# A change to a kernel

A Trainium2 kernel in Tile. Each change is traced through the code before it is run; then its result is given, and at the end why.

## The inputs

From the reference program:

~~~python
D_MODEL = 2048
BATCH = 1
SEQ = 256
DEPTH = 2
MIX_WIDTH = D_MODEL
N_MLSTM_HEADS = 4
MLSTM_HEAD_DIM = MIX_WIDTH // 2 // N_MLSTM_HEADS
MLSTM_WIDTH = N_MLSTM_HEADS * MLSTM_HEAD_DIM
N_RET_HEADS = 4
RET_HEAD_DIM = MIX_WIDTH // 2 // N_RET_HEADS
RET_WIDTH = N_RET_HEADS * RET_HEAD_DIM
CONV_WIDTH = 4
GATE_SOFTCAP = 15.0
CHUNK = 128
ROPE_BASE = 10000.0
EVEN_IN_WIDTH = 4 * MLSTM_WIDTH + 2 * N_MLSTM_HEADS + 4 * RET_WIDTH
N_ATTN_HEADS = 16
ATTN_HEAD_DIM = MIX_WIDTH // N_ATTN_HEADS
N_IDX_HEADS = 16
IDX_HEAD_DIM = 64
MAX_TOPK = 256
Q_BLOCK = 128
ODD_IN_WIDTH = (N_ATTN_HEADS * ATTN_HEAD_DIM + 2 * ATTN_HEAD_DIM
                + N_IDX_HEADS * IDX_HEAD_DIM + IDX_HEAD_DIM + N_IDX_HEADS)
REL_BUCKETS = 32
REL_MAX_DISTANCE = 128
D_FF = 4 * D_MODEL
N_EVEN = (DEPTH + 1) // 2
N_ODD = DEPTH // 2
EPS = 1e-6
kernel_name = "hybrid_mlstm_retention_dsa_trunk"
_drawn_inputs = setup_inputs
def setup_inputs(seed: int = 0) -> dict:
    key = jax.random.key(seed)
    ks = jax.random.split(key, 20)
    f32 = jnp.float32
    nrm = lambda k, shp: jax.random.normal(k, shp, f32)
    gate_b = jnp.concatenate([
        0.1 * nrm(ks[10], (N_EVEN, N_MLSTM_HEADS)),
        jnp.linspace(3.0, 6.0, N_MLSTM_HEADS, dtype=f32)[None, :] + 0.1 * nrm(ks[11], (N_EVEN, N_MLSTM_HEADS)),
    ], axis=-1)
    return {
        "x": nrm(ks[0], (BATCH, SEQ, D_MODEL)),
        "c": nrm(ks[1], (BATCH, D_MODEL)),
        "ada_w": nrm(ks[2], (DEPTH, D_MODEL, 6 * D_MODEL)) * D_MODEL ** -0.5,
        "ada_b": 0.01 * nrm(ks[3], (DEPTH, 6 * D_MODEL)),
        "norm1_g": 1.0 + 0.02 * nrm(ks[4], (DEPTH, D_MODEL)),
        "norm2_g": 1.0 + 0.02 * nrm(ks[5], (DEPTH, D_MODEL)),
        "mlp_w1": nrm(ks[6], (DEPTH, D_MODEL, D_FF)) * D_MODEL ** -0.5,
        "mlp_w2": nrm(ks[7], (DEPTH, D_FF, D_MODEL)) * D_FF ** -0.5,
        "even_w_in": nrm(ks[8], (N_EVEN, D_MODEL, EVEN_IN_WIDTH)) * D_MODEL ** -0.5,
        "even_conv_w": nrm(ks[9], (N_EVEN, CONV_WIDTH, 2 * MLSTM_WIDTH)) * CONV_WIDTH ** -0.5,
        "even_gate_b": gate_b,
        "even_head_norm_g": 1.0 + 0.02 * nrm(ks[12], (N_EVEN, N_MLSTM_HEADS + N_RET_HEADS, MLSTM_HEAD_DIM)),
        "even_w_out": nrm(ks[13], (N_EVEN, MIX_WIDTH, D_MODEL)) * MIX_WIDTH ** -0.5,
        "odd_w_in": nrm(ks[14], (N_ODD, D_MODEL, ODD_IN_WIDTH)) * D_MODEL ** -0.5,
        "odd_q_norm_g": 1.0 + 0.02 * nrm(ks[15], (N_ODD, ATTN_HEAD_DIM)),
        "odd_k_norm_g": 1.0 + 0.02 * nrm(ks[16], (N_ODD, ATTN_HEAD_DIM)),
        "odd_w_out": nrm(ks[17], (N_ODD, MIX_WIDTH, D_MODEL)) * MIX_WIDTH ** -0.5,
        "rel_bias": 0.5 * nrm(ks[18], (REL_BUCKETS, N_ATTN_HEADS)),
    }
def setup_inputs(seed=0):
    import zlib
    import numpy as np
    out = dict(_drawn_inputs(seed))
    spreads = {}
    factors = {'norm1_g': 3.724,
     'even_head_norm_g': 6.058,
     'odd_q_norm_g': 8.0,
     'odd_k_norm_g': 8.0,
     'rel_bias': 4.139}
    for name, (base, spread) in spreads.items():
        noise = np.random.default_rng([zlib.crc32(name.encode()), seed]).standard_normal(out[name].shape)
        drawn = base * np.exp(spread * noise) if base else spread * noise
        out[name] = __import__('jax').numpy.asarray(drawn.astype(out[name].dtype))
    for name, factor in factors.items():
        out[name] = (out[name] * factor).astype(out[name].dtype)
    return out
~~~

## The kernel

This version passes the check below. Parts that the changes do not touch are left out, as marked.

~~~python
import math
from contextlib import ExitStack
import numpy as np
import concourse.bass as bass
import concourse.tile as tile
from concourse import mybir
from concourse._compat import with_exitstack
F32 = mybir.dt.float32
F32R = mybir.dt.float32r
I32 = mybir.dt.int32
AF = mybir.ActivationFunctionType
OP = mybir.AluOpType
AX = mybir.AxisListType
PSUM = bass.MemoryType.PSUM
DRAM = bass.MemoryType.DRAM
P = 128
T = 256
D = 2048
KT = D // P
DFF = 8192
EPS = 1e-6
NEG = -3.0e38
TAKEN = -3.4e38
# ... lines 24 to 28 left out
def _cuts(d):
    out, o = {}, 0
    for n, w in d.items():
        out[n] = (o, w)
        o += w
    return out, o
# ... lines 35 to 68 left out
def bcast(ap, n):
    a = [list(s) for s in ap.ap]
    return bass.AP(tensor=ap.tensor, offset=ap.offset, ap=[a[0], [0, n]] + a[1:])
def back(ap):
    a = [list(s) for s in ap.ap]
    return bass.AP(tensor=ap.tensor, offset=ap.offset + a[1][1] - 1, ap=[a[0], [-1, a[1][1]]])
@with_exitstack
def tile_trunk(ctx: ExitStack, tc: tile.TileContext, io, out):
    nc = tc.nc
    V, S, G, PE, SP = nc.vector, nc.scalar, nc.gpsimd, nc.tensor, nc.sync
    keep = ctx.enter_context(tc.tile_pool(name="keep", bufs=1))
    hsp = ctx.enter_context(tc.tile_pool(name="hsp", bufs=18))
    wp = ctx.enter_context(tc.tile_pool(name="wp", bufs=3))
    tmp = ctx.enter_context(tc.tile_pool(name="tmp", bufs=3))
    small = ctx.enter_context(tc.tile_pool(name="small", bufs=4))
    lin = ctx.enter_context(tc.tile_pool(name="lin", bufs=4, space=PSUM))
    mix = ctx.enter_context(tc.tile_pool(name="mix", bufs=1, space=PSUM))
    dram = ctx.enter_context(tc.tile_pool(name="dram", bufs=1, space=DRAM))
    free = [0, 1, 2, 3]
    def bank(which=None):
        if which is None:
            which = free.pop(0)
            free.append(which)
        return mix.tile([P, 512], F32, tag=f"M{which}", name=f"M{which}")
    def lbank():
        return lin.tile([P, 512], F32, tag="L", name="L")
    def sums(n):
        return [lbank() if i < 4 else bank(i - 4) for i in range(n)]
    def mm(o, a, b, start=True, stop=True):
        PE.matmul(o, a, b, start=start, stop=stop, skip_group_check=True)
    c0o, c0w = _cuts(_C0)
    c0 = keep.tile([P, c0w], F32, name="c0")
    SP.dma_start(c0, io["c0"])
    ident, ones = c0[:, 0:128], c0[:, 128:256]
    one1 = c0[:, 128:129]
    epsc = keep.tile([P, 1], F32, name="epsc")
    V.memset(epsc, EPS)
    adab = io["ada_b"].rearrange("l (r p) -> l r p", p=P)
    prm = keep.tile([P, 384], F32, name="prm")
    x = io["x"][0]
    xT = keep.tile([P, KT, T], F32, name="xT")
    mod = [keep.tile([P, 96], F32, name=f"mod{l}") for l in range(2)]
    acol = keep.tile([P, 2, 2, KT], F32, name="acol")
    cond = keep.tile([P, KT], F32, name="cond")
    rows_of = [
        [(adab[0], 96), (io["c"][0].rearrange("(r p) -> r p", p=P), 16),
         (io["even_head_norm_g"][0].rearrange("h (r p) -> (h r) p", p=P), 16)],
        [(adab[1], 96), (io["norm1_g"][0].rearrange("(r p) -> r p", p=P), 16),
         (io["norm2_g"][0].rearrange("(r p) -> r p", p=P), 16)],
        [(io["norm1_g"][1].rearrange("(r p) -> r p", p=P), 16),
         (io["norm2_g"][1].rearrange("(r p) -> r p", p=P), 16),
         (io["even_conv_w"][0].rearrange("j (r p) -> (j r) p", p=P), 64),
         (io["odd_q_norm_g"], 1), (io["odd_k_norm_g"], 1)],
    ]
    def load_rows(i):
        r = tmp.tile([P, P], F32, tag="rows", bufs=3, name="rows")
        o = 0
        for ap, n in rows_of[i]:
            SP.dma_start(r[o:o + n, :], ap)
            o += n
        return r, o
    def put_rows(i, r, n):
        b = bank()
        PE.transpose(b[:, 0:n], r[0:n, :], ident[0:n, 0:n])
        V.tensor_copy(prm[:, i * 128:i * 128 + n], b[:, 0:n])
    bada = [prm[:, 0:96], prm[:, 128:224]]
# ... lines 135 to 139 left out
    def newton(y, v, a):
        V.tensor_tensor(a, y, y, op=OP.mult)
        V.scalar_tensor_tensor(a, a, -0.5, v, op0=OP.mult, op1=OP.mult)
        V.scalar_tensor_tensor(y, a, 1.5, y, op0=OP.add, op1=OP.mult)
    def rsqrt(y, v, n):
        a = small.tile([P, 16], F32, tag="rs_a", name="rs_a")[:, :n]
        V.tensor_scalar(y.bitcast(I32), v.bitcast(I32), 1, None, op0=OP.logical_shift_right)
        V.tensor_scalar(y.bitcast(I32), y.bitcast(I32), -1, 0x5F3759DF, op0=OP.mult, op1=OP.add)
        for _ in range(3):
            newton(y, v, a)
    def st(n, tag):
        return small.tile([P, 16], F32, tag=tag, name=tag)[:, :n]
    def spread(cols, which=None):
        dg = tmp.tile([P, T], F32, tag="diag", bufs=2, name="diag")
        for t in range(2):
            V.tensor_scalar(dg[:, t * P:(t + 1) * P], ident, cols[:, t:t + 1], None, op0=OP.mult)
        b = bank(which)
        mm(b[:, 0:T], ones, dg)
        return b[:, 0:T]
    def hs_tile():
        return hsp.tile([P, 2 * T], F32R, tag="hs", name="hs")
    def split_to_hs(src):
        h = hs_tile()
        S.copy(h[:, 0:T], src)
        V.tensor_tensor(h[:, T:2 * T], src, h[:, 0:T].bitcast(F32), op=OP.subtract)
        return h
    def wsplit(raw, n):
        wh = wp.tile([P, 1024], F32R, tag="wh", name="wh")
        wl = wp.tile([P, 1024], F32R, tag="wl", name="wl")
        with tc.high_priority(offset=60):
            S.copy(wh[:, :n], raw[:, :n])
            V.tensor_tensor(wl[:, :n], raw[:, :n], wh[:, :n].bitcast(F32), op=OP.subtract)
        return wh, wl
    def wload(W, k0, kper, cols):
        w = sum(c1 - c0_ for c0_, c1 in cols)
        raw = wp.tile([P, 1024], F32, tag="raw", bufs=4, name="raw")
        rv = raw[:, :kper * w].rearrange("p (k c) -> p k c", k=kper)
        o = 0
        for a, b in cols:
            SP.dma_start(rv[:, :, o:o + b - a],
                         W[k0 * P:(k0 + kper) * P, a:b].rearrange("(k p) c -> p k c", p=P))
            o += b - a
        return wsplit(raw, kper * w)
    def tmul(o, h, wh, wl, c, m, start, stop):
        mm(o[0:m, 0:2 * T], wh[:, c:c + m], h[:, 0:2 * T], start=start, stop=False)
        mm(o[0:m, 0:T], wl[:, c:c + m], h[:, 0:T], start=False, stop=stop)
    def linear(W, nk, kper, cols, hget, plan, evac, banks, stag=1, fill=None):
        w = sum(b - a for a, b in cols)
        bs = [None] * len(plan)
        batch = []
        steps = list(range(0, nk, kper))
        for i, k0 in enumerate(steps):
            batch.append((k0, wload(W, k0, kper, cols)))
            if fill is not None:
                fill()
            if len(steps) - 1 - i < stag and i != len(steps) - 1:
                continue
            hh = {k: hget(k) for kb, _ in batch for k in range(kb, kb + kper)}
            for j, tl in enumerate(plan):
                if bs[j] is None:
                    bs[j] = banks(j)
                for q, (c, m) in enumerate(tl):
                    for kb, (wh, wl) in batch:
                        for kk in range(kper):
                            k = kb + kk
                            f = tmul if len(tl) == 1 else nmul2(q)
                            f(bs[j], hh[k], wh, wl, kk * w + c, m, k == 0 and q == 0, k == nk - 1)
                if k == nk - 1:
                    evac(j, bs[j])
            batch = []
    def nmul2(q):
        qs = slice(q * T, (q + 1) * T)
        def f(o, h, wh, wl, c, m, start, stop):
            mm(o[0:m, qs], wh[:, c:c + m], h[:, 0:T], start=start, stop=False)
            mm(o[0:m, qs], wh[:, c:c + m], h[:, T:2 * T], start=False, stop=False)
            mm(o[0:m, qs], wl[:, c:c + m], h[:, 0:T], start=False, stop=stop)
        return f
    PAIRS = [[(0, P), (P, P)], [(2 * P, P), (3 * P, P)]]
    def linear_n(W, nk, kper, c0_, hget, evac, fill=None):
        bs = [lbank() for _ in range(2)]
        for k0 in range(0, nk, kper):
            wh, wl = wload(W, k0, kper, [(c0_, c0_ + 512)])
            if fill is not None:
                fill()
            for t in range(2):
                for kk in range(kper):
                    k = k0 + kk
                    nmul(bs[t], hget(k), t, wh[:, kk * 512:(kk + 1) * 512], wl[:, kk * 512:(kk + 1) * 512],
                         k == 0, k == nk - 1)
        for t in range(2):
            evac(t, bs[t])
    def nmul(o, h, t, wh, wl, start, stop):
        hi = h[:, t * P:(t + 1) * P]
        lo = h[:, T + t * P:T + (t + 1) * P]
        mm(o, hi, wh, start=start, stop=False)
        mm(o, hi, wl, start=False, stop=False)
        mm(o, lo, wh, start=False, stop=stop)
    def put_sum(dst, b, m=P):
        t = tmp.tile([P, T], F32, tag="half", name="half")
        S.copy(t[0:m], b[0:m, T:2 * T])
        V.tensor_tensor(dst, b[0:m, 0:T], t[0:m], op=OP.add)
    def row_sums(dst, tiles, func=AF.Copy, which=None):
        b = bank(which)
        for i, t in enumerate(tiles):
            PE.transpose(b[:, i * P:(i + 1) * P], t, ident)
        for i in range(len(tiles)):
            j = tmp.tile([P, P], F32, tag="junk", bufs=2, name="junk")
            S.activation(j, b[:, i * P:(i + 1) * P], func, accum_out=dst[:, i:i + 1])
    def ada_cols(l, acc, c, hf):
        ks = slice(c * KT + 8 * hf, c * KT + 8 * hf + 8)
        cs = st(8, "adac")
        for q in range(2):
            row_sums(cs[:, 4 * q:4 * q + 4], [acc[:, j * P:(j + 1) * P] for j in range(4 * q, 4 * q + 4)], which=3)
        V.tensor_tensor(mod[l][:, ks], cs, bada[l][:, ks], op=OP.add)
        if c in (1, 4):
            n = c // 3
            V.scalar_tensor_tensor(acol[:, l, n, 8 * hf:8 * hf + 8], mod[l][:, ks], 1.0,
                                   ngain[l, n][:, 8 * hf:8 * hf + 8], op0=OP.add, op1=OP.mult)
    def ada_steps(chunks):
        for l, c in chunks:
            for hf in range(2):
                acc = wp.tile([P, 1024], F32, tag="acc", bufs=2, name="acc")
                for kr in range(KT):
                    r = wp.tile([P, 1024], F32, tag="ada", bufs=2, name="ada")
                    cs = c * D + hf * 1024
                    SP.dma_start(r, io["ada_w"][l, kr * P:(kr + 1) * P, cs:cs + 1024])
                    if kr == 0:
                        V.tensor_scalar(acc, r, cond[:, kr:kr + 1], None, op0=OP.mult)
                    else:
                        V.scalar_tensor_tensor(acc, r, cond[:, kr:kr + 1], acc, op0=OP.mult, op1=OP.add)
                    if kr == KT - 1:
                        ada_cols(l, acc, c, hf)
                    yield
    class Fill:
        def __init__(self, chunks, slots):
            self.g = ada_steps(chunks)
            self.n = 32 * len(chunks)
            self.rate = self.n / max(1, slots - 2)
            self.due = 0.0
            self.done = 0
        def __call__(self):
            self.due += self.rate
            while self.done < min(self.n, int(self.due)):
                next(self.g)
                self.done += 1
        def flush(self):
            for _ in self.g:
                pass
    def shift(l, c):
        return mod[l][:, c * KT:(c + 1) * KT]
    class Norm:
        def __init__(self):
            self.acc = tmp.tile([P, T], F32, tag="ssq", bufs=1, name="ssq")
            self.n = 0
            self.last = []
        def add(self, k):
            s = tmp.tile([P, T], F32, tag="sq", bufs=3, name="sq")
            S.activation(s, xT[:, k, :], AF.Square)
            if self.n == 0:
                V.tensor_copy(self.acc, s)
            elif self.n < KT - 2:
                V.tensor_tensor(self.acc, self.acc, s, op=OP.add)
            else:
                self.last.append(s)
            if self.n == 9:
                w = st(1, "warm")
                S.activation(w, s[:, 0:1], AF.Sqrt)
            self.n += 1
        def finish(self, l, n):
            b = bank()
            mm(b[:, 0:T], ones, self.acc, start=True, stop=False)
            mm(b[:, 0:T], ones, self.last[0], start=False, stop=False)
            mm(b[:, 0:T], ones, self.last[1], start=False, stop=True)
            y = tmp.tile([P, T], F32, tag="nm", bufs=1, name="nm")
            v, a = (tmp.tile([P, T], F32, tag="sq", bufs=3, name="sq") for _ in range(2))
            S.activation(y, b[:, 0:T], AF.Sqrt, scale=1.0 / D, bias=epsc)
            V.tensor_scalar(v, b[:, 0:T], 1.0 / D, EPS, op0=OP.mult, op1=OP.add)
            V.reciprocal(y, y)
            newton(y, v, a)
            rb = y
            sh = shift(l, 3 * n)
            hs = []
            for k in range(KT):
                t = tmp.tile([P, T], F32, tag="half", name="half")
                V.scalar_tensor_tensor(t, xT[:, k, :], acol[:, l, n, k:k + 1], rb, op0=OP.mult, op1=OP.mult)
                h = hs_tile()
                S.activation(h[:, 0:T], t, AF.Identity, bias=sh[:, k:k + 1])
                V.scalar_tensor_tensor(h[:, T:2 * T], t, sh[:, k:k + 1], h[:, 0:T].bitcast(F32),
                                       op0=OP.add, op1=OP.subtract)
                hs.append(h)
            return hs
    def residual(W, nk, hget, gate, norm, groups, stag, fill):
        k0 = 0
        for plan, banks in groups:
            n = sum(len(tl) for tl in plan)
            first = [k0 + sum(len(tl) for tl in plan[:j]) for j in range(len(plan))]
            def evac(j, b, plan=plan, first=first):
                for q in range(2):
                    k = first[j] + (q if len(plan[j]) == 2 else 0)
                    V.scalar_tensor_tensor(xT[:, k, :], b[:, q * T:(q + 1) * T], gate[:, k:k + 1], xT[:, k, :],
                                           op0=OP.mult, op1=OP.add)
                    if norm is not None and (q == 1 or len(plan[j]) == 2):
                        norm.add(k)
            linear(W, nk, 1, [(k0 * P, (k0 + n) * P)], hget, plan, evac, banks, stag=stag, fill=fill)
            k0 += n
    def out_groups():
        plan = [[(2 * j * P, P), ((2 * j + 1) * P, P)] for j in range(4)]
        return [(plan, lambda j: lbank())] * 2
    def mlp_groups():
        plan = [[(6 * P, P), (7 * P, P)]] + [[(j * P, P)] for j in range(6)]
        plan = plan[1:] + plan[:1]
        return [(plan, lambda j: lbank() if j < 4 else bank(j - 4))] * 2
    def mlp(l, hs, fill1, fill2, norm):
        with ExitStack() as es:
            zp = es.enter_context(tc.tile_pool(name=f"z{l}", bufs=1))
            z = [None] * (DFF // P)
            rot_ = [0]
            def banks1(j):
                rot_[0] += 1
                i = rot_[0] % 7
                return lbank() if i < 4 else bank(i - 4)
            free[:] = [3]
            for g in range(DFF // 512):
                def evac(j, b, g=g):
                    a = tmp.tile([P, T], F32, tag="half", name="half")
                    put_sum(a, b)
                    zt = zp.tile([P, T], F32, tag=f"z{4 * g + j}", name="z")
                    V.scalar_tensor_tensor(zt, a, 0.0, a, op0=OP.max, op1=OP.mult)
                    z[4 * g + j] = zt
                linear(io["mlp_w1"][l], KT, 2, [(g * 512, (g + 1) * 512)], lambda k: hs[k],
                       [[(j * P, P)] for j in range(4)], evac, banks1, fill=fill1)
            if fill1 is not None:
                fill1.flush()
            residual(io["mlp_w2"][l], DFF // P, lambda k: split_to_hs(z[k]), shift(l, 5), norm, mlp_groups(), 2,
                     fill2)
            if fill2 is not None:
                fill2.flush()
            free[:] = [0, 1, 2, 3]
    wE = io["even_w_in"][0]
    v_of = {}
    hs = [None] * KT
    mixs = ExitStack()
    vp = mixs.enter_context(tc.tile_pool(name="vp", bufs=3))
    gp = mixs.enter_context(tc.tile_pool(name="gp", bufs=1))
    emat = []
    def vtile():
        v = vp.tile([P, 2, 2, 260], F32, tag="v", name="v")
        G.memset(v[:, :, :, 256:257], 1.0)
        return v
    def put_v(v, t, b):
        S.copy(v[:, t, :, 0:256], b.rearrange("p (h c) -> p h c", h=2))
    with ExitStack() as es:
        sp0 = es.enter_context(tc.tile_pool(name="start", bufs=1))
        r0, n0 = load_rows(0)
        turns = ["wh", "wl"] * 2 + ["raw"] * 4 + ["wh", "wl"]
        def wraw(name="raw"):
            tag = turns.pop(0)
            turns.append(tag)
            return wp.tile([P, 1024], F32, tag=tag, bufs=4 if tag == "raw" else 3, name=name)
        xn = [[wraw("xn") for _ in range(2)] for _ in range(2)]
        for t in range(2):
            for q in range(2):
                SP.dma_start(xn[t][q], x[t * P:(t + 1) * P, q * 1024:(q + 1) * 1024])
        rows = [load_rows(i) for i in (1, 2)]
        put_rows(0, r0, n0)
        S.activation(cond, prm[:, 96:112], AF.Silu)
        for i in (1, 2):
            put_rows(i, *rows[i - 1])
        ss, v, r = st(4, "nv"), st(2, "nw"), st(2, "nr")
        for t in range(2):
            for q in range(2):
                junk = wp.tile([P, 1024], F32, tag="acc", bufs=2, name="junk")
                S.activation(junk, xn[t][q], AF.Square, accum_out=ss[:, 2 * q + t:2 * q + t + 1])
        V.tensor_tensor(v, ss[:, 0:2], ss[:, 2:4], op=OP.add)
        V.tensor_scalar(v, v, 1.0 / D, EPS, op0=OP.mult, op1=OP.add)
        rsqrt(r, v, 2)
        for q in range(2):
            for t in range(2):
                V.tensor_scalar(xn[t][q], xn[t][q], r[:, t:t + 1], None, op0=OP.mult)
            for k in range(0, 8, 2):
                b = bank()
                for i in range(4):
                    PE.transpose(b[:, i * P:(i + 1) * P],
                                 xn[i % 2][q][:, (k + i // 2) * P:(k + i // 2 + 1) * P], ident)
                S.copy(xT[:, 8 * q + k:8 * q + k + 2, :].rearrange("p k t -> p (k t)"), b)
        free[:] = [3]
        def cond_pair(pr):
            acc = sp0.tile([P, 2, T], F32, tag="acc0", bufs=2, name="acc0")
            for kq in range(4):
                ar = sp0.tile([P, 4, 2, T], F32, tag="ar", bufs=4, name="ar")
                for c in range(2):
                    SP.dma_start(ar[:, :, c, :],
                                 io["ada_w"][0, kq * 512:(kq + 1) * 512, c * D + pr * T:c * D + (pr + 1) * T]
                                 .rearrange("(k p) c -> p k c", p=P))
                for kr in range(4):
                    cc = cond[:, kq * 4 + kr:kq * 4 + kr + 1]
                    if kq == 0 and kr == 0:
                        V.tensor_scalar(acc, ar[:, kr], cc, None, op0=OP.mult)
                    else:
                        V.scalar_tensor_tensor(acc, ar[:, kr], cc, acc, op0=OP.mult, op1=OP.add)
            cs = st(4, "adac")
# ... lines 441 to 448 left out
            for k in (2 * pr, 2 * pr + 1):
                hf = sp0.tile([P, T], F32, tag="hf", bufs=8, name="hf") if k < HALF else tmp.tile([P, T], F32, tag="half", name="half")
                S.activation(hf, xT[:, k, :], AF.Identity, scale=acol[:, 0, 0, k:k + 1], bias=shift(0, 0)[:, k:k + 1])
                hs[k] = split_to_hs(hf)
                out[k] = hf
            return out
        HALF = KT // 2
        for s in range(3):
            v_of[s] = vtile()
        q0 = vp.tile([P, 2 * T], F32, tag="q0", bufs=1, name="q0")
        wcols = [(2048, 3072), (6152, 6664), (0, 256)]
        nb = sums(6)
        nb = [nb[2 * i:2 * i + 2] for i in range(3)]
        q0b = bank(2)
        hfs = {}
        for pr in range(HALF // 2):
            ws = {}
            hfs.update(cond_pair(pr))
            for k in (2 * pr, 2 * pr + 1):
                ws[k] = [wraw() for _ in range(2)]
                for i, o, (a, b) in zip((0, 1, 1), (0, 0, 512), wcols):
                    SP.dma_start(ws[k][i][:, o:o + b - a], wE[k * P:(k + 1) * P, a:b])
            for k in (2 * pr, 2 * pr + 1):
                w, hf = ws[k], hfs[k]
# ... lines 473 to 476 left out
                for e in range(2):
                    mm(q0b[:, e * T:(e + 1) * T], w[1][:, 512 + e * P:512 + (e + 1) * P], hf,
                       k == 0 and e == 0, k == HALF - 1)
        for s in range(3):
            for t in range(2):
                put_v(v_of[s], t, nb[s][t])
        S.copy(q0, q0b)
        fill = Fill([(0, 2), (0, 3), (0, 4)], 104)
        expm = gp.tile([P, 2, 4], F32, name="expm")
        c1o, c1w = _cuts(_C1)
        c1 = sp0.tile([P, c1w], F32, name="c1")
        cneg, tri = c1[:, 0:256], c1[:, 256:384]
        selr = c1[0:4, 384:896]
        def gates():
            gb = small.tile([8, 1], F32, tag="gb", bufs=1, name="gb")
            SP.dma_start(gb, io["even_gate_b"].rearrange("o g -> g o"))
            V.tensor_scalar(gb, gb, 1.0 / 15.0, None, op0=OP.mult)
            wg = tmp.tile([P, KT, 8], F32, tag="diag", bufs=2, name="wg")
            SP.dma_start(wg, wE[:, 4096:4104].rearrange("(k p) c -> p k c", p=P))
            wgh, wgl = wsplit(wg.rearrange("p k c -> p (k c)"), KT * 8)
            gbk = bank()
            for k in range(KT):
                tmul(gbk, hs[k], wgh, wgl, k * 8, 8, k == 0, k == KT - 1)
            gl = sp0.tile([8, 2, T], F32, name="gl")
            gr, ls = gl[:, 0, :], gl[:, 1, :]
# ... lines 502 to 506 left out
            gc = gp.tile([P, 2, 16], F32, name="gc")
            b = bank()
            for t in range(2):
                PE.transpose(b[:, t * 16:t * 16 + 8], gr[:, t * P:(t + 1) * P], ident[0:8, 0:8])
                PE.transpose(b[:, t * 16 + 8:t * 16 + 16], ls[:, t * P:(t + 1) * P], ident[0:8, 0:8])
            V.tensor_copy(gc.rearrange("p a b -> p (a b)"), b[:, 0:32])
            lfc = gp.tile([P, 2, 4], F32, name="lfc")
            V.tensor_scalar(lfc, gc[:, :, 12:16], -1.0, None, op0=OP.mult)
            b = bank()
            mm(b[:, 0:4], tri, lfc[:, 0, :])
            mm(b[:, 4:8], ones, lfc[:, 0, :], start=True, stop=False)
            mm(b[:, 4:8], tri, lfc[:, 1, :], start=False, stop=True)
            bc = gp.tile([P, 2, 4], F32, name="bc")
            V.tensor_copy(bc.rearrange("p a b -> p (a b)"), b[:, 0:8])
            ac = gp.tile([P, 2, 4], F32, name="ac")
            V.tensor_tensor(ac, gc[:, :, 0:4], bc, op=OP.subtract)
            b = bank()
            for t in range(2):
                PE.transpose(b[0:4, t * P:(t + 1) * P], ac[:, t, :], ident)
            mt = sp0.tile([4, 2, T], F32, name="mt")
            m0, m1 = mt[:, 0, :], mt[:, 1, :]
            V.tensor_scalar(m0, b[0:4, 0:T], 0.0, None, op0=OP.max)
            d = 1
            while d < T:
# ... lines 531 to 533 left out
                d *= 2
            b = bank()
            for t in range(2):
                PE.transpose(b[:, t * 4:t * 4 + 4], m0[:, t * P:(t + 1) * P], ident[0:4, 0:4])
            V.tensor_tensor(expm.rearrange("p a b -> p (a b)"), b[:, 0:8], bc.rearrange("p a b -> p (a b)"), op=OP.add)
            S.activation(expm, expm, AF.Exp, scale=-1.0)
            for h in range(4):
                b = bank()
                mm(b[:, 0:T], selr[:, h * P:(h + 1) * P], m0)
                E = gp.tile([P, 384], F32, tag=f"E{h}", name="E")
# ... lines 544 to 546 left out
                S.activation(E[:, T:], E[:, T:], AF.Exp, bias=ac[:, 1, h:h + 1])
                emat.append(E)
        qk = sums(7)
        for k in range(KT):
            if k >= 12:
                fill()
                fill()
            if k == 8:
                SP.dma_start(c1, io["c1"])
                gates()
            for i in range(2):
                c = 256 + 896 * i
                if k < 8:
                    w = wraw()
                    SP.dma_start(w[:, 0:896], wE[k * P:(k + 1) * P, c:c + 896])
                else:
                    w = wload(wE, k, 1, [(c, c + 896)])
                for j in range(7):
                    g = 7 * i + j
                    o, a, z = qk[g // 2], k == 0 and g % 2 == 0, k == KT - 1
                    if k < 8:
                        mm(o[:, g % 2 * T:g % 2 * T + T], w[:, j * P:(j + 1) * P], hfs[k], a, z)
                    else:
                        nmul2(g % 2)(o, hs[k], *w, j * P, P, a, z)
            if k % 2 == 1 and k < HALF:
                hfs.update(cond_pair((HALF + k - 1) // 2))
    mp = mixs.enter_context(tc.tile_pool(name="mp", bufs=1))
    c2o, c2w = _cuts(_C2)
    c2 = mp.tile([P, c2w], F32, name="c2")
    SP.dma_start(c2, io["c2"])
    cos, sin = c2[:, 0:256], c2[:, 256:512]
    y = [None] * KT
    def mix_head(hd, qt, kt, v, gate, weight, ml):
        b = bank()
        for dd in range(2):
            mm(b[:, 0:T], kt[:, dd, 0:P], qt[:, dd, :], start=dd == 0, stop=dd == 1)
        for dd in range(2):
            mm(b[:, T:T + P], kt[:, dd, P:T], qt[:, dd, P:T], start=dd == 0, stop=dd == 1)
        pt = mp.tile([P, 384], F32, tag="pt", bufs=2, name="pt")
        if ml is not None:
            V.scalar_tensor_tensor(pt, b[:, 0:384], 1.0 / 16.0, weight, op0=OP.mult, op1=OP.mult)
        else:
# ... lines 589 to 599 left out
        yn = mp.tile([P, 2, T], F32, tag="yn", bufs=2, name="yn")
# ... lines 601 to 623 left out
        yt = mp.tile([P, 2, T], F32, tag=f"y{hd}", name="y")
        for e in range(2):
            V.scalar_tensor_tensor(yt[:, e, :], gate[:, e, :], hng[:, 2 * hd + e:2 * hd + e + 1],
                                   tb[:, e * T:(e + 1) * T], op0=OP.mult, op1=OP.mult)
            y[2 * hd + e] = yt[:, e, :]
    def hget(k):
        return hs[k]
    parts = {}
    def have(hd, what, t):
        d = parts.setdefault(hd, {})
        d[what] = t
        if len(d) == 3:
            if hd < 4:
                v, weight, ml = v_of[hd // 2], emat[hd], hd
            else:
                v, weight, ml = v_of[hd // 2], rmask[hd - 4], None
            mix_head(hd, d["q"], d["k"], lambda t: v[:, t, hd % 2, :], d["g"], weight, ml)
    def two(b):
        return b.rearrange("p (e t) -> p e t", e=2)
    def take_o(hd):
        def f(b):
            g = mp.tile([P, 2, T], F32, tag="gate", bufs=3, name="gate")
            S.activation(g, two(b), AF.Sigmoid)
            have(hd, "g", g)
        return f
    def take_g(hd):
        def f(b):
            g = mp.tile([P, 2, T], F32, tag="gate", bufs=3, name="gate")
            S.activation(g, two(b), AF.Silu)
            have(hd, "g", g)
        return f
    def conv(hd, what):
        base = 2 * hd + (8 if what == "k" else 0)
        def f(b, t=None):
            if t is None:
                t = mp.tile([P, 2, T], F32, tag="hraw", bufs=2, name="hraw")
                S.copy(t, two(b))
            c = mp.tile([P, 2, T], F32, tag="cv", bufs=2, name="cv")
# ... lines 662 to 667 left out
            g = mp.tile([P, 2, T], F32, tag="qk", bufs=9, name="qk")
# ... lines 669 to 671 left out
    def rot(hd, what):
        def f(b):
            a = mp.tile([P, 2, T], F32, tag="cv", bufs=2, name="cv")
            t = mp.tile([P, 2, T], F32, tag="hraw", bufs=2, name="hraw")
            V.tensor_tensor(a, two(b), bcast(sin, 2), op=OP.mult)
            V.tensor_tensor(t, two(b), bcast(cos, 2), op=OP.mult)
            g = mp.tile([P, 2, T], F32, tag="qk", bufs=9, name="qk")
            V.tensor_tensor(g[:, 0, :], t[:, 0, :], a[:, 1, :], op=OP.subtract)
            V.tensor_tensor(g[:, 1, :], t[:, 1, :], a[:, 0, :], op=OP.add)
            have(hd, what, g)
        return f
    def segment(*units):
        n = len(units)
        linear(wE, KT, 4 // n, [(c, c + 256) for c, _ in units], hget, PAIRS[:n],
               lambda j, b: units[j][1](b), lambda j: lbank(), fill=fill)
    def u(what, hd):
        if hd < 4:
            c = {"q": 0, "k": 1024, "g": 3072}[what] + 256 * hd
            return (c, take_o(hd) if what == "g" else conv(hd, what))
        c = {"q": 4104, "k": 5128, "g": 7176}[what] + 256 * (hd - 4)
        return (c, take_g(hd) if what == "g" else rot(hd, what))
    qkr = []
    for j in range(7):
        t = mp.tile([P, 2, T], F32, tag=f"y{j}", name="qkr")
        S.copy(t, two(qk[j]))
        qkr.append(t)
    free[:] = [3]
    nb = sums(6)
    nb = [nb[2 * i:2 * i + 2] for i in range(3)]
    q0b = bank(2)
    for k in range(HALF, KT):
        w = [wload(wE, k, 1, wcols[:1]), wload(wE, k, 1, wcols[1:])]
        fill()
        for s in range(3):
            for t in range(2):
                wh, wl = (x_[:, s % 2 * 512:s % 2 * 512 + 512] for x_ in w[s // 2])
                nmul(nb[s][t], hs[k], t, wh, wl, k == HALF, k == KT - 1)
        for e in range(2):
            nmul2(e)(q0b, hs[k], *w[1], 512 + e * P, P, k == HALF and e == 0, k == KT - 1)
        j = k - HALF
        if j < 7:
            conv(*((j + 1, "q") if j < 3 else (j - 3, "k")))(None, qkr[j])
    for s in range(3):
        for t in range(2):
            va = v_of[s][:, t, :, 0:256]
            V.tensor_tensor(va, va, nb[s][t].rearrange("p (h c) -> p h c", h=2), op=OP.add)
    V.tensor_tensor(q0, q0, q0b, op=OP.add)
# ... lines 719 to 722 left out
    v_of[3] = vtile()
    linear_n(wE, KT, 2, 6664, hget, lambda t, b: put_v(v_of[3], t, b), fill=fill)
    rmask = []
    for h in range(4):
        m = gp.tile([P, 384], F32, tag=f"E{h}", name="rmask")
        SP.dma_start(m, io["c4"][:, h * 384:(h + 1) * 384])
        rmask.append(m)
    segment(u("g", 4), u("q", 4))
    for t in range(2):
        for q in range(2):
            xn = wp.tile([P, 1024], F32, tag="raw", bufs=4, name="xn")
            SP.dma_start(xn, x[t * P:(t + 1) * P, q * 1024:(q + 1) * 1024])
            for k in range(0, 8, 4):
                b = bank()
                for i in range(4):
                    PE.transpose(b[:, i * P:(i + 1) * P], xn[:, (k + i) * P:(k + i + 1) * P], ident)
                S.copy(xT[:, 8 * q + k:8 * q + k + 4, t * P:(t + 1) * P], b.rearrange("p (k t) -> p k t", k=4))
    segment(u("k", 4), u("g", 5))
    segment(u("q", 5), u("k", 5))
# ... lines 742 to 745 left out
    def yget(k):
        if k not in ys:
            ys[k] = split_to_hs(y[k])
        return ys[k]
    nrm = Norm()
    residual(io["even_w_out"][0], KT, yget, shift(0, 2), nrm, out_groups(), 3, fill)
    fill.flush()
    mixs.close()
    hs = nrm.finish(0, 1)
    nrm = Norm()
    mlp(0, hs, Fill([(0, 5), (1, 0), (1, 1)], 128), Fill([(1, 2), (1, 3), (1, 4)], 128), nrm)
    hs = nrm.finish(1, 0)
    wO = io["odd_w_in"][0]
    with ExitStack() as es:
        ap = es.enter_context(tc.tile_pool(name="ap", bufs=1))
        c3 = ap.tile([P, 640], F32, name="c3")
        SP.dma_start(c3, io["c3"])
        cq = c3[:, 0:256]
        rb_ = ap.tile([32, 16], F32, name="relb")
        SP.dma_start(rb_, io["rel_bias"])
        b = bank()
        mm(b[0:16, 0:384], rb_, c3[0:32, 256:640])
        bv = ap.tile([16, 384], F32, name="bv")
        V.tensor_copy(bv, b[0:16, 0:384])
        bd = dram.tile([16, 384], F32, name="bd")
        SP.dma_start(bd, bv)
        bias = ap.tile([P, 16, T], F32, name="bias")
        SP.dma_start(bias, bass.AP(tensor=bd[:, :].tensor, offset=bd[:, :].offset,
                                   ap=[[1, P], [384, 16], [1, T]]))
        kT = ap.tile([P, T], F32, name="kT")
        vT = ap.tile([P, T], F32, name="vT")
        ik = ap.tile([P, T], F32, name="ik")
        iwT = ap.tile([16, T], F32, name="iwT")
        vN = ap.tile([P, 2, P], F32, name="vN")
        iw = ap.tile([P, 2, 16], F32, name="iw")
        iqw = []
        def evac_s(j, b):
            if j == 0:
                S.copy(kT, b[:, 0:T])
                V.tensor_copy(vT, b[:, T:2 * T])
                v, f, ms = st(2, "hv"), st(2, "hf"), st(2, "hm")
# ... lines 787 to 792 left out
                V.scalar_tensor_tensor(kT, kT, g, fb, op0=OP.mult, op1=OP.mult)
                tb = bank()
                for t in range(2):
                    PE.transpose(tb[:, t * P:(t + 1) * P], vT[:, t * P:(t + 1) * P], ident)
                V.tensor_copy(vN.rearrange("p a b -> p (a b)"), tb[:, 0:T])
            else:
                S.copy(ik, b[:, 0:T])
                V.tensor_copy(iwT, b[0:16, T:2 * T])
                tb = bank()
                for t in range(2):
                    PE.transpose(tb[:, t * 16:(t + 1) * 16], iwT[:, t * P:(t + 1) * P], ident[0:16, 0:16])
                V.tensor_scalar(iw.rearrange("p a b -> p (a b)"), tb[:, 0:32], 0.25 * 0.125, None, op0=OP.mult)
        linear(wO, KT, 2, [(2048, 2304), (3328, 3392), (3328, 3408)], hget_ := (lambda k: hs[k]),
               [[(0, P), (P, P)], [(2 * P, P), (3 * P, 16)]], evac_s, lambda j: lbank())
        sc1 = ap.tile([P, T], F32, name="sc1")
        sc0 = ap.tile([P, P], F32, name="sc0")
        def evac_iq(base):
            def f(j, b):
                iq2 = ap.tile([P, 2, T], F32, tag="iq", bufs=2, name="iq")
                S.copy(iq2.rearrange("p e t -> p (e t)"), b)
                for e in range(2):
                    index_pair(iq2[:, e, :], base + 2 * j + e)
            return f
        def index_pair(iq, n):
            bb = [bank(), bank()]
            for c0_, c1_, q0, q1 in ((0, T, P, T), (T, 384, 0, P)):
                for hh in range(2):
                    ps = slice(64 * hh, 64 * hh + 64)
                    mm(bb[hh][:, c0_:c1_], iq[ps, q0:q1], ik[ps, 0:c1_ - c0_])
            for hh in range(2):
                r = ap.tile([P, 384], F32, tag="ri", bufs=2, name="ri")
# ... lines 824 to 826 left out
                if hd == 0:
                    V.tensor_scalar(sc1, r[:, 0:T], w1, None, op0=OP.mult)
                    V.tensor_scalar(sc0, r[:, T:384], w0, None, op0=OP.mult)
                else:
                    V.scalar_tensor_tensor(sc1, r[:, 0:T], w1, sc1, op0=OP.mult, op1=OP.add)
                    V.scalar_tensor_tensor(sc0, r[:, T:384], w0, sc0, op0=OP.mult, op1=OP.add)
        for s in range(2):
            linear(wO, KT, 2, [(2304 + 512 * s, 2816 + 512 * s)], hget_, PAIRS, evac_iq(4 * s), lambda j: lbank())
        m8 = ap.tile([P, 8], F32, name="m8")
        nsel = ap.tile([P, 384], F32, name="nsel")
# ... lines 837 to 845 left out
        def attend(hd, qt, rq):
            lb = bank()
            mm(lb[:, 0:T], qt[:, P:T], kT)
            mm(lb[:, T:384], qt[:, 0:P], kT[:, 0:P])
            lg = ap.tile([P, 384], F32, tag="lg", bufs=2, name="lg")
            V.scalar_tensor_tensor(lg[:, 0:T], lb[:, 0:T], rq[:, 1:2], back(bias[:, hd, :]), op0=OP.mult, op1=OP.add)
            V.scalar_tensor_tensor(lg[:, T:], lb[:, T:384], rq[:, 0:1], back(bias[:, hd, 0:P]), op0=OP.mult, op1=OP.add)
            mx, sm = st(2, "mx"), st(2, "sm")
            cut = (slice(0, T), slice(T, 384))
            for i in range(2):
                V.tensor_tensor_reduce(out=lg[:, cut[i]], in0=lg[:, cut[i]], in1=nsel[:, cut[i]], scale=1.0,
                                       scalar=NEG, op0=OP.add, op1=OP.max, accum_out=mx[:, i:i + 1])
            V.tensor_scalar(mx, mx, -1.0, None, op0=OP.mult)
            for i in range(2):
                S.activation(lg[:, cut[i]], lg[:, cut[i]], AF.Exp, bias=mx[:, i:i + 1], accum_out=sm[:, i:i + 1])
            V.reciprocal(sm, sm)
            for i in range(2):
                V.tensor_scalar(lg[:, cut[i]], lg[:, cut[i]], sm[:, i:i + 1], None, op0=OP.mult)
            tb = bank()
            PE.transpose(tb[:, 0:P], lg[:, T:384], ident)
            PE.transpose(tb[:, P:T], lg[:, 0:P], ident)
            PE.transpose(tb[:, T:384], lg[:, P:T], ident)
            pt = ap.tile([P, 384], F32, tag="pt", bufs=2, name="pt")
            S.copy(pt, tb[:, 0:384])
            ob = bank()
            mm(ob[:, 0:T], vN[:, 0, :], pt[:, 0:T], start=True, stop=False)
            mm(ob[:, P:T], vN[:, 1, :], pt[:, T:384], start=False, stop=True)
            o = ap.tile([P, T], F32, tag=f"o{hd}", name="o")
            V.tensor_copy(o, ob[:, 0:T])
            oT[hd] = o
        for s in range(4):
            def evac_q(j, b, s=s):
                qt = ap.tile([P, 2, T], F32, tag="qt", bufs=4, name="qt")
                S.copy(qt.rearrange("p e t -> p (e t)"), b)
                v, f, ms = st(4, "hv"), st(4, "hf"), st(4, "hm")
                row_sums(ms, [qt[:, i // 2, (i % 2) * P:(i % 2 + 1) * P] for i in range(4)], AF.Square)
                V.tensor_scalar(v, ms, 1.0 / 128.0, EPS, op0=OP.mult, op1=OP.add)
                rsqrt(f, v, 4)
                V.tensor_scalar(f, f, 128.0 ** -0.5, None, op0=OP.mult)
                for e in range(2):
                    attend(4 * s + 2 * j + e, qt[:, e, :], f[:, 2 * e:2 * e + 2])
            linear(wO, KT, 2, [(512 * s, 512 * s + 512)], hget_, PAIRS, evac_q, lambda j: lbank())
        os_ = {}
        def oget(k):
            if k not in os_:
                os_[k] = split_to_hs(oT[k])
            return os_[k]
        nrm = Norm()
        residual(io["odd_w_out"][0], KT, oget, shift(1, 2), nrm, out_groups(), 3, None)
    hs = nrm.finish(1, 1)
    mlp(1, hs, Fill([(1, 5)], 100), None, None)
    with ExitStack() as es:
        op_ = es.enter_context(tc.tile_pool(name="op", bufs=4))
        for c in range(4):
            for t in range(2):
                b = lin.tile([P, 512], F32, tag="L", name="L")
                for i in range(4):
                    PE.transpose(b[:, i * P:(i + 1) * P], xT[:, 4 * c + i, t * P:(t + 1) * P], ident)
                o = op_.tile([P, 512], F32, name="o")
                (S.copy if t else V.tensor_copy)(o, b)
                SP.dma_start(out[0, t * P:(t + 1) * P, c * 512:(c + 1) * 512], o)
_INS = ['x', 'c', 'ada_w', 'ada_b', 'norm1_g', 'norm2_g', 'mlp_w1', 'mlp_w2', 'even_w_in', 'even_conv_w',
        'even_gate_b', 'even_head_norm_g', 'even_w_out', 'odd_w_in', 'odd_q_norm_g', 'odd_k_norm_g',
        'odd_w_out', 'rel_bias']
_OUTS = [((1, 256, 2048), 'float32')]
def kernel(**inputs):
    import concourse.bacc as _bacc
    import concourse.tile as _tile
    from concourse import mybir as _mybir
    from concourse.bass_utils import run_bass_kernel_spmd as _run
    nc = _bacc.Bacc("TRN2", target_bir_lowering=False, num_devices=1)
    arrays, args = {}, {}
    for name in _INS:
        a = np.ascontiguousarray(inputs[name])
        arrays[f"in_{name}_dram"] = a
        args[name] = nc.dram_tensor(f"in_{name}_dram", a.shape, _mybir.dt.from_np(a.dtype),
                                    kind="ExternalInput").ap()
    for name, a in shape_constants().items():
        arrays[f"const_{name}_dram"] = a
        args[name] = nc.dram_tensor(f"const_{name}_dram", a.shape, _mybir.dt.from_np(a.dtype),
                                    kind="ExternalInput").ap()
    shape, dtype = _OUTS[0]
    out = nc.dram_tensor("out_0_dram", shape, _mybir.dt.from_np(np.dtype(dtype)), kind="ExternalOutput").ap()
    with _tile.TileContext(nc) as tc:
        tile_trunk(tc, args, out)
    r = _run(nc, [arrays], core_ids=[0])
    return r.results[0]["out_0_dram"]
~~~

## The check

Each version is built for the chip and then run in the instruction-level simulator with its race detector on. The run must end, and the outputs must be finite and agree with the reference within bounds. A version can fail by a data race, a semaphore race, a deadlock, NaN or inf, wrong values, a read of memory that it has not written, or a refusal by the build. The simulator fills memory that was never written with NaN and refuses most reads of bytes that still belong to an earlier tile. Tile gives a tile its slot at its first write; tiles of one tag take their slots in the order in which the code first writes them, while other ready work may be reordered; a deadlock over slots is found when the kernel is built.

## Change 1, to the kernel above

~~~diff
--- before.py
+++ after.py
@@ -328,7 +328,7 @@
                                        op0=OP.add, op1=OP.subtract)
                 hs.append(h)
             return hs
-    def residual(W, nk, hget, gate, norm, groups, stag, fill):
+    def residual(W, nk, hget, gate, norm, groups, stag, fill, done=None):
         k0 = 0
         for plan, banks in groups:
             n = sum(len(tl) for tl in plan)
@@ -340,16 +340,22 @@
                                            op0=OP.mult, op1=OP.add)
                     if norm is not None and (q == 1 or len(plan[j]) == 2):
                         norm.add(k)
+                    if done is not None and (q == 1 or len(plan[j]) == 2):
+                        done(k)
             linear(W, nk, 1, [(k0 * P, (k0 + n) * P)], hget, plan, evac, banks, stag=stag, fill=fill)
             k0 += n
     def out_groups():
         plan = [[(2 * j * P, P), ((2 * j + 1) * P, P)] for j in range(4)]
         return [(plan, lambda j: lbank())] * 2
     def mlp_groups():
-        plan = [[(6 * P, P), (7 * P, P)]] + [[(j * P, P)] for j in range(6)]
-        plan = plan[1:] + plan[:1]
-        return [(plan, lambda j: lbank() if j < 4 else bank(j - 4))] * 2
-    def mlp(l, hs, fill1, fill2, norm):
+        out = []
+        for pairs in (1, 1):
+            wide = 8 - 2 * pairs
+            plan = [[(j * P, P)] for j in range(wide)]
+            plan += [[((wide + 2 * j) * P, P), ((wide + 2 * j + 1) * P, P)] for j in range(pairs)]
+            out.append((plan, lambda j: lbank() if j < 4 else bank(j - 4)))
+        return out
+    def mlp(l, hs, fill1, fill2, norm, done=None):
         with ExitStack() as es:
             zp = es.enter_context(tc.tile_pool(name=f"z{l}", bufs=1))
             z = [None] * (DFF // P)
@@ -370,8 +376,8 @@
                        [[(j * P, P)] for j in range(4)], evac, banks1, fill=fill1)
             if fill1 is not None:
                 fill1.flush()
-            residual(io["mlp_w2"][l], DFF // P, lambda k: split_to_hs(z[k]), shift(l, 5), norm, mlp_groups(), 2,
-                     fill2)
+            residual(io["mlp_w2"][l], DFF // P, lambda k: split_to_hs(z[k]), shift(l, 5), norm, mlp_groups(),
+                     2 if done else 2, fill2, done)
             if fill2 is not None:
                 fill2.flush()
             free[:] = [0, 1, 2, 3]
@@ -893,17 +899,20 @@
         nrm = Norm()
         residual(io["odd_w_out"][0], KT, oget, shift(1, 2), nrm, out_groups(), 3, None)
     hs = nrm.finish(1, 1)
-    mlp(1, hs, Fill([(1, 5)], 100), None, None)
-    with ExitStack() as es:
-        op_ = es.enter_context(tc.tile_pool(name="op", bufs=4))
-        for c in range(4):
-            for t in range(2):
-                b = lin.tile([P, 512], F32, tag="L", name="L")
-                for i in range(4):
-                    PE.transpose(b[:, i * P:(i + 1) * P], xT[:, 4 * c + i, t * P:(t + 1) * P], ident)
-                o = op_.tile([P, 512], F32, name="o")
-                (S.copy if t else V.tensor_copy)(o, b)
-                SP.dma_start(out[0, t * P:(t + 1) * P, c * 512:(c + 1) * 512], o)
+    ready = set()
+    def put_out(k):
+        ready.add(k)
+        c = k // 4
+        if not all(i in ready for i in range(4 * c, 4 * c + 4)):
+            return
+        o = wp.tile([P, 1024], F32, tag="ada", bufs=2, name="o")
+        for t in range(2):
+            b = bank(3) if c < 2 or (c == 2 and t == 0) else lbank()
+            for i in range(4):
+                PE.transpose(b[:, i * P:(i + 1) * P], xT[:, 4 * c + i, t * P:(t + 1) * P], ident)
+            (S.copy if t else V.tensor_copy)(o[:, t * 512:(t + 1) * 512], b)
+            SP.dma_start(out[0, t * P:(t + 1) * P, c * 512:(c + 1) * 512], o[:, t * 512:(t + 1) * 512])
+    mlp(1, hs, Fill([(1, 5)], 100), None, None, put_out)
 _INS = ['x', 'c', 'ada_w', 'ada_b', 'norm1_g', 'norm2_g', 'mlp_w1', 'mlp_w2', 'even_w_in', 'even_conv_w',
         'even_gate_b', 'even_head_norm_g', 'even_w_out', 'odd_w_in', 'odd_q_norm_g', 'odd_k_norm_g',
         'odd_w_out', 'rel_bias']
~~~

### Trace

1. The diff, hunk by hunk.
 - `residual` gains `done=None`. `evac` calls `done(k)` under the same condition as `norm.add(k)`, touching only what the callback touches.
 - `mlp_groups` rebuilds its plan from `pairs in (1, 1)`. It affects bank tags L and M0 to M2 and the column offsets.
 - `mlp` gains `done=None` and passes it to `residual`. `2 if done else 2` gives stag 2.
 - The tail loop and its pool `op` go. `put_out` replaces them, using xT, `wp` tag `ada` (bufs=2), M3, L, and DMAs to `out`. It is handed to `mlp(1, ...)`.

2. Is the plan the same as before? `wide = 8 - 2 = 6`, giving singles at columns 0, 128, ..., 640. Then one pair is `((6 + 0) * P, P), (7 * P, P)`, columns 768 and 896. The old code rotated its leading pair to the end, so it gave the same list. Seven entries use L four times and M0, M1, M2 via `bank(j - 4)`. The lambda captures only `lbank` and `bank`, not a loop variable. In `mlp_groups`, `out = []` is local to that function, so `put_out` still sees the kernel argument `out`. `n = sum(len(tl))` is 8 per group, so k0 is 0 and then 8.

3. When does `done(k)` run relative to the writes of xT? For a single, `k = first[j]` in both trips of q. Trip q=0 adds columns 0:T and trip q=1 adds T:2T; `done` runs only at q=1, after both `V.scalar_tensor_tensor` calls on xT[:, k, :]. For the pair, q=0 writes block 6 and calls done(6), then q=1 writes block 7 and calls done(7). `first` for group 1 is 0,1,2,3,4,5,6; for group 2 it is 8,...,13,14. Every k from 0 to 15 is announced once, after its final write.

4. Which calls of `put_out` go past the guard? k=0,1,2 return. At k=3, `ready` holds 0 to 3, so c=0 is emitted. k=4,5,6 return and k=7 emits c=1. k=11 emits c=2 and k=15 emits c=3. Each emits t=0 and t=1, so the eight DMAs cover rows t*128 to t*128+127 and columns c*512 to c*512+511. That is all of out[0], each element once. The transposed sources are blocks 4c to 4c+3, all of them in `ready`. xT is rewritten by nothing afterwards: group 2 writes blocks 8 to 15 only.

5. Is M3 free when the transposes need it? `free[:] = [3]` is set in `mlp`, and M3's other user there is `row_sums(..., which=3)` from Fill. `fill1.flush()` stands before `residual`, and `fill2` is None. So M3 has no pending partial use from the generator. In phase one, `banks1` reaches `bank(i - 4)` with i at most 6, so M0 to M2. With bufs=1 the order of M3 in `put_out` is c0t0, c0t1, c1t0, c1t1, c2t0. The second tile's first transpose waits for the release of the first, which depends on four transposes and one copy, all earlier in program order. No cycle comes from that.

6. Do the L tiles in group 2 leave a slot for `put_out`? Group 2 opens four L tiles for j=0 to 3 at its first step, and they live for 64 steps. At k=11 the code is in evac(3), with the final matmuls and evacuations of j=0 to 3 already written. c=2, t=1 takes an L slot, the one whose release hangs on evac(0). At k=15 the two L tiles take the next slots, released by evac(1) and evac(2). Had c=0 or c=1 used L, the release of group 1's tiles would be the question, but `c < 2` sends those to M3. For c=2, t=0 M3 is used, already released by c=1's copy. Group 2's own first L writes precede these in the code, so slot order and program order agree.

7. Could PE deadlock on the interleaving? At the last step of group 1, PE has j=3's matmuls, then c=0's transposes, then j=4's matmuls. The transposes wait for V's update of xT block 3, which waits for j=3's matmuls, all earlier on PE. The copy of c0t0 on V, then c0t1 on S, depend on those transposes. The batch is (62, 63) with two `wh`/`wl` pairs among three buffers, and the two `hs` tiles are already loaded before the j loop. Nothing in this chain waits for j=4. That closes it.

8. `evac` is called when `k == nk - 1`, with k left over from the inner loops. For i=62, 63-62 = 1 is under stag 2 and i is not the last, so it continues; at i=63 the inner k ends at 63. Each j evacuates once per group.

9. Accumulation in the pair's bank: at k0=0 the batch holds only k=0. q=0 starts with `start=True`, q=1 without. The PSUM page of the Trainium skill states that a first_mm matmul clears bits for the whole bank over the quadrants written; columns T:2T then overwrite. This plan entry is unchanged in content. The four transposes into one bank each write their own 128 columns and add nothing.

10. The new tile `o`: `wp.tile([P, 1024])` in tag `ada`, same shape and dtype as the Fill tiles, so no added space; the removed pool `op` returns 4 × 2 KiB. All Fill tiles of the tag are written before `residual`, and their readers are the V accumulations already issued by the flush. c=0 and c=1 take the two slots; c=2 needs c=0's slot and waits for both of its DMAs. Each DMA reads only the half that its own copy wrote: t=0 by V, t=1 by S. No NaN half is read.

11. The SP queue: c=0's DMAs come after all group 1 weight loads in code order. They depend on copies that depend on group 1's matmuls and hence on those loads only. If group 2's raw loads are moved ahead, they wait for raw slots freed by splits. No loop arises.

12. Operands: `S.copy` and `V.tensor_copy` read PSUM and write SBUF in fp32, which is legal. PE reads SBUF xT and `ident`; SP reads SBUF and writes DRAM. xT, `ident`, `wp`, `lin` and `mix` are opened on the outer context, so closing `zp` touches none of them.

13. With the removed block goes only its pool and its late order; tracked dependencies on xT replace that order. mlp(0) passes no `done`, so it behaves as before. The left-out lines do not bear on this change.

14. Weighing: no fault was found. The riskiest new access is `lbank()` at c=2, t=1, while group 2 holds L. It is closed by evac(0) standing before the call and by `c == 2 and t == 0` limiting the M3 use. The forecast is that the run ends with correct values.

Verdict before the run: it passes the check (chance of passing: 95 in 100).

### Result

The version passed the check.

## Why change 1 passed

A near version deadlocked:

~~~text
DeadlockException: Deadlock detected!
Tile wh_22840 (needed by I-22842, InstTensorCopy from kernel.py::170) is waiting for a slot of tag 'wh' (without tag= or offset=, a tile's tag is its name) of pool 'wp' (bufs=3); all of that tag's slots are held by wh_22822, wh_22828, wh_22834.
Tile hs_23363 (needed by I-23364, InstTensorCopy from kernel.py::163) is waiting for a slot of tag 'hs' (without tag= or offset=, a tile's tag is its name) of pool 'hsp' (bufs=18); all of that tag's slots are held by hs_22856, hs_22859, hs_22862, hs_22865, hs_22868, hs_22871, hs_23032, hs_23066, hs_23093, hs_23120, hs_23147, hs_23174, hs_23201, hs_23228, hs_23255, hs_23282, hs_23309, hs_23336.
[cut]
~~~

From that version to this one:

~~~diff
--- before.py
+++ after.py
@@ -349,7 +349,11 @@
         return [(plan, lambda j: lbank())] * 2
     def mlp_groups():
-        plan = [[(6 * P, P), (7 * P, P)]] + [[(j * P, P)] for j in range(6)]
-        plan = plan[1:] + plan[:1]
-        return [(plan, lambda j: lbank() if j < 4 else bank(j - 4))] * 2
+        out = []
+        for pairs in (1, 1):
+            wide = 8 - 2 * pairs
+            plan = [[(j * P, P)] for j in range(wide)]
+            plan += [[((wide + 2 * j) * P, P), ((wide + 2 * j + 1) * P, P)] for j in range(pairs)]
+            out.append((plan, lambda j: lbank() if j < 4 else bank(j - 4)))
+        return out
     def mlp(l, hs, fill1, fill2, norm, done=None):
         with ExitStack() as es:
@@ -374,5 +378,5 @@
                 fill1.flush()
             residual(io["mlp_w2"][l], DFF // P, lambda k: split_to_hs(z[k]), shift(l, 5), norm, mlp_groups(),
-                     6 if done else 2, fill2, done)
+                     2 if done else 2, fill2, done)
             if fill2 is not None:
                 fill2.flush()
~~~

The easiest place to break was the batching at the end of `linear`. While `len(steps) - 1 - i < stag`, each step but the last appends a `wload` result without issuing its matmuls. The j loop then uses every batched pair for each plan entry, so no `wh` is released before the last entry, the one with two halves in one PSUM tile, and its q=0 half already needs them all before q=1 reads the first.

With 64 steps and stag 2, only i=62 is held back. The final batch is steps 62 and 63: two `wh` and two `wl` tiles in a pool with `bufs=3`. The line `2 if done else 2` keeps this.

The near version had `6 if done else 2` for the call with `put_out`. There i=58 to 62 are held back, so six pairs are wanted at once. The message shows this: three `wh` tiles held and wh_22840 waiting for the `wh` tag. The fourth split cannot get a slot until matmuls that need that split have run. The `hs` wait, with 18 held, is likely a consequence of the same block.

The rewritten `mlp_groups` yields the same plan in both versions, so the stag value alone decides. The rule comes from the code's `bufs=3` and the message's slot cycle. The version before the change also passed with stag 2.

On a chip. No chip run of this version is shown, and a pass in the simulator leaves that open.

The trace in hindsight. Step 7 decided it: the batch "(62, 63) with two `wh`/`wl` pairs among three buffers". Step 8 counts the same hold-back correctly.

One false step, harmless: 11 says the copies depend "on those loads only". Group 1's matmuls also read `split_to_hs(z[k])`, which comes from the earlier `mlp_w1` loads. Those loads also precede in code, so no loop follows.

Step 14 names the L slot as riskiest; the near version shows that the batch depth was the tighter place. The pass settles the doubts of steps 5, 6, 10 and 11 about M3, L, `ada` slots and the SP queue, as far as the build and simulator go. No step rested on left-out lines.

To carry over. When a change alters how many steps `linear` holds back before its matmuls, count the `wh` and `wl` tiles that the whole batch keeps live and compare them with the tag's `bufs`.
